# A change to a kernel

A Trainium2 kernel in raw Bass. Each change is traced through the code before it is run; then its result is given, and at the end why.

## The inputs

From the reference program:

~~~python
D_MODEL = 1024
BATCH = 1
SEQ = 256
DEPTH = 2
MIX_WIDTH = D_MODEL
N_MIXERS = 4
GROUP_WIDTH = MIX_WIDTH // N_MIXERS
N_GROUP_HEADS = 4
HEAD_DIM = GROUP_WIDTH // N_GROUP_HEADS
SHORT_CONV_WIDTH = 3
CHUNK = 128
IDX_HEADS = 4
IDX_DIM = 64
TOPK_MAX = 256
CONF_CONV_WIDTH = 31
Q_BLOCK = 128
ROPE_THETA = 10000.0
FFN_HIDDEN = -(-8 * D_MODEL // (3 * 256)) * 256
NORM_EPS = 1e-6
LN_EPS = 1e-5
NEG = -1e30
SPLIT_SIZES = (GROUP_WIDTH, GROUP_WIDTH, GROUP_WIDTH,
               GROUP_WIDTH, GROUP_WIDTH,
               GROUP_WIDTH, GROUP_WIDTH, GROUP_WIDTH,
               IDX_HEADS * IDX_DIM, IDX_DIM, IDX_HEADS,
               GROUP_WIDTH, GROUP_WIDTH)
IN_COLS = sum(SPLIT_SIZES)
DEPTH_2 = 1
GRID_W = 64
CTX_LEN = 256
D_MIX = D_MODEL
D_MLSTM = D_MIX // 2
MLSTM_HEADS = 4
MLSTM_DH = D_MLSTM // MLSTM_HEADS
QKV_BLOCK = 4
N_QKV_BLOCKS = D_MLSTM // QKV_BLOCK
CONV_K = 3
D_FOURIER = D_MIX - D_MLSTM
FOURIER_GROUPS = 4
D_IN_PROJ = 2 * D_MLSTM + D_FOURIER
def setup_inputs(seed=0):
    out = dict(first_inputs(seed))
    for name, value in second_inputs(seed + 1).items():
        if name != "x":
            out[name + "_2"] = value
    return out
def setup_inputs(seed=0):
    import zlib
    import numpy as np
    out = dict(_drawn_inputs(seed))
    spreads = {}
    factors = {'gmlp_ln_b': 3.81,
     'b_conf': 3.083,
     'g_post_ffn_2': 4.79,
     'mlstm_norm_w_2': 2.848,
     'b_router_group_2': 2.685,
     'b_router_expert_2': 5.661}
    for name, (base, spread) in spreads.items():
        noise = np.random.default_rng([zlib.crc32(name.encode()), seed]).standard_normal(out[name].shape)
        drawn = base * np.exp(spread * noise) if base else spread * noise
        out[name] = jnp.asarray(drawn.astype(out[name].dtype))
    for name, factor in factors.items():
        out[name] = (out[name] * factor).astype(out[name].dtype)
    return out
~~~

## The kernel

This version passes the check below. Parts that the changes do not touch are left out, as marked.

~~~python
from collections import deque
from contextlib import ExitStack
import numpy as np
import concourse.bass as bass
from concourse import mybir
F32, F32R, I32 = mybir.dt.float32, mybir.dt.float32r, mybir.dt.int32
ALU = mybir.AluOpType
ACT = mybir.ActivationFunctionType
AX = mybir.AxisListType
P = 128
T = 256
NT = T // P
D = 1024
KD = D // P
DEPTH = 2
# ... lines 16 to 33 left out
NE, EPG, NG = 16, 4, 4
DE = 512
CAP = 64
FIXED = 4
SORTED = NE - FIXED
OVER = 8
NCHUNK = NE + OVER
PASSES = [(0, 1), (2, 3), (6, 7), (4,), (8, 9), (5,), (10, 11), tuple(range(12, NE))] + [(c, c + 1) for c in range(NE, NCHUNK, 2)]
NPASS = len(PASSES)
MAIN = NPASS - OVER // 2
# ... lines 44 to 47 left out
HALVES = [(p, kind, h, e) for p in range(NPASS) for kind in range(3) for h in range(2) for e in range(len(PASSES[p]))]
EXTRA = 2
PLACES = EXTRA + 2 * RING
LENT_Y, LENT_A = (9,), (17, 18)
LENT = LENT_Y + LENT_A
LATE = (36, 37)
def homes():
    home, before, loads = {}, {}, {}
# ... lines 56 to 73 left out
HOME, BEFORE, LOADS = homes()
T_OFF, T_OVER = NE + OVER - FIXED, 2 * (NE + OVER - FIXED)
GRID_W, POS_BASE, ROPE_THETA = 64, 10000.0, 10000.0
# ... lines 77 to 87 left out
K_ID, K_COS, K_SIN = 0, P, P + 2 * HD
# ... lines 89 to 106 left out
N_SCRATCH = 13440
class Banks:
    def __init__(self):
        self.count, self.at = [0] * 8, {}
# ... lines 111 to 119 left out
    for bank, name in [
        (0, "tx1_00"), (1, "tx1_01"), (2, "tx1_10"), (3, "tx1_11"), (4, "vqi0"), (5, "vqi1"), (6, "kwi0"),
        (7, "kwi1"), (0, "da"), (1, "dg"), (2, "riT0"), (3, "riT1"), (4, "qk0"), (5, "qk1"), (2, "sc0a"),
        (0, "sc0b"), (3, "sc1a"), (6, "sc1b"), (7, "guv0"), (6, "guv1"), (1, "ab"), (4, "ac"), (5, "ah"),
        (2, "rqT0"), (3, "rqT1"), (6, "mix0"), (7, "mix1"), (4, "lg0a"), (2, "lg0b"), (5, "lg1a"), (6, "lg1b"), (7, "cvT"), (0, "ybT"),
        (0, "wo0"), (1, "wo1"), (2, "wo2"), (3, "wo3"), (4, "pT0"), (5, "pT1a"), (6, "pT1b"), (7, "cnT"),
# ... lines 126 to 197 left out
class Results:
    def __init__(self, filled, drained, plan, base):
        self.filled, self.drained, self.plan, self.base = filled, drained, plan, base
    def index(self, name, i):
        bank, n = self.plan.at[name]
        return bank, self.base[bank] + n + i
    def room(self, eng, name, i=0):
        bank, n = self.index(name, i)
        eng.wait_ge(self.drained[bank], n + 1)
    def done(self, ins, name):
        ins.then_inc(self.filled[self.plan.at[name][0]], 1)
    def ready(self, eng, name, i=0):
        bank, n = self.index(name, i)
        eng.wait_ge(self.filled[bank], n + 1)
    def moved(self, ins, name):
        ins.then_inc(self.drained[self.plan.at[name][0]], 1)
    def arrived(self, eng, name, i=0):
        bank, n = self.index(name, i)
        eng.wait_ge(self.drained[bank], n + 2)
# ... lines 217 to 231 left out
def build(nc, a, out):
    ctx = ExitStack()
    with ctx:
        placed = {}
        def sb(name, shape):
            placed[name] = -(-nc.sbuf_base // 32) * 32
            return ctx.enter_context(nc.sbuf_tensor(name, shape, F32))
        def rounded_place(name, of, at, *shape):
            return nc.alloc_sbuf_tensor_at(name, [P, *shape], F32R, offset=placed[of] + 4 * at)
        def sem(name):
            return ctx.enter_context(nc.semaphore(name))
        bank = [ctx.enter_context(nc.psum_tensor(f"bank{n}", [P, 512], F32)) for n in range(8)]
# ... lines 244 to 257 left out
        rstd = sb("rstd", [P, 8])
        half = sb("half", [P, 8])
# ... lines 260 to 334 left out
        gb = again.take(2, D)
# ... lines 336 to 357 left out
        count, start, key, order = again.take(NE), again.take(NE), again.take(SORTED), again.take(SORTED)
# ... lines 359 to 381 left out
        hidden_t = const[:, K_COS + DE:K_COS + 2 * DE].rearrange("p (j s) -> p j s", j=4)
# ... lines 383 to 385 left out
        tmp = Region(scratch, N_SCRATCH, ctx_at).take(4, 512)
# ... lines 387 to 392 left out
        squared = Region(scratch, N_SCRATCH, cb_at).take(NT, D)
# ... lines 394 to 433 left out
        ss_ready, rstd_ready, xn_ready = sem("ss_ready"), sem("rstd_ready"), sem("xn_ready")
# ... lines 435 to 446 left out
        x_ready, zeros_ready, pre_ready, act_ready = sem("x_ready"), sem("zeros_ready"), sem("pre_ready"), sem("act_ready")
# ... lines 448 to 453 left out
        half_in = [sem(f"half{n}_in") for n in range(PLACES + len(LENT) + len(LATE))]
        first_half = [sem(f"{w}_half_used") for w in ("gate", "up", "down")]
# ... lines 456 to 458 left out
        out_ready, out_stored = sem("out_ready"), sem("out_stored")
        block = ctx.enter_context(nc.Block())
        def layer_results(l):
            return Results(filled, drained, LAY, [l * n for n in LAY.count])
        M01, M23 = 32 * DEPTH, 16 * DEPTH
        sec = Results(filled, drained, SEC, [DEPTH * n for n in LAY.count])
        B1, B0 = NFB // 2, (NFB + 1) // 2
        @block.sync
        def _(sp):
# ... lines 468 to 470 left out
            for l in range(DEPTH):
# ... lines 472 to 476 left out
                def ada_part(b):
                    if b >= 2:
                        sp.wait_ge(ada_step, ADA_STEPS * l + 8 * (b - 1))
                    half = slice(2048 * (b % 2), 2048 * (b % 2 + 1))
                    if l == 0:
                        sp.dma_start(m[:, 0, half], a["w_ada"][b // 2, :, half]).then_inc(ada_in[b % 2], 16)
                    else:
                        for j in range(2):
                            sp.dma_start(m[:, b % 2, 2048 * j:2048 * (j + 1)],
                                         a["w_ada"][4 + b // 2 * 2 + j, :, half]).then_inc(ada_in[b % 2], 16)
# ... lines 487 to 539 left out
                if l == DEPTH - 1:
# ... lines 541 to 546 left out
            sp.wait_ge(ada_step, ADA_STEPS * DEPTH)
            for s in range(2):
                sp.dma_start(m[:, s, :], a["w_in_2"][s]).then_inc(m_in[s], 16)
            sp.wait_ge(block_used[1], B1 * DEPTH + 1)
            sp.dma_start(gfin, a["g_final"].partition_broadcast(P)).then_inc(pos_in, 16)
            sp.dma_start(pos.rearrange("p t d -> p (t d)"), a["pos"]).then_inc(pos_in, 16)
            sp.dma_start(gb.rearrange("p q d -> p (q d)"), a["g_post"].partition_broadcast(P)).then_inc(gains_in, 16)
            sp.wait_ge(drained[3], DEPTH * LAY.count[3] + 1)
# ... lines 555 to 563 left out
            def half_piece(expert, kind, h):
                at = slice(kind * 4096 + h * 2048, kind * 4096 + (h + 1) * 2048)
                return a["experts"][bass.ds(expert, 1), :, at].rearrange("a p n -> p (a n)")
            def load_half(q, expert):
                p, kind, h, e = HALVES[q]
# ... lines 569 to 572 left out
                if q in BEFORE:
                    used_p, used, used_h, _ = HALVES[BEFORE[q]]
                    if used_h == 0:
                        sp.wait_ge(first_half[used], used_p + 1)
                    else:
                        sec.ready(sp, (f"eG{used_p}", f"eU{used_p}", f"eD{used_p}1")[used])
                sp.dma_start(ring_half[HOME[q]], src).then_inc(half_in[HOME[q]], 16)
            def load_pass(p, experts):
                for q, (of, _, _, e) in enumerate(HALVES):
                    if of == p and q > LENT[-1]:
                        load_half(q, experts[e])
            def chosen_experts(p):
                return [sp.value_load(table_i[0:1, c - FIXED:c - FIXED + 1], min_val=0, max_val=NE - 1) for c in PASSES[p]]
            def load_first(*qs):
                for q in qs:
                    p, _, _, e = HALVES[q]
                    load_half(q, PASSES[p][e])
# ... lines 590 to 595 left out
            sp.wait_ge(x_ready, 4)
            load_first(*LENT_A)
            for p in range(FIXED // 2):
                load_pass(p, PASSES[p])
            sp.wait_ge(table_ready, 1)
            for p in range(FIXED // 2, MAIN):
                load_pass(p, chosen_experts(p))
            with sp.If(sp.value_load(table_i[0:1, T_OVER:T_OVER + 1], min_val=0, max_val=OVER) > 0):
# ... lines 604 to 612 stand in the diff
                for n, (lhsT, rhs) in enumerate(pairs):
                    ins = pe.matmul(out_, lhsT, rhs, start=first and n == 0, stop=last and n == len(pairs) - 1,
                                    skip_group_check=not (first and last))
                return ins
            def split_chain(out_, pairs, first=True, last=True):
                n = len(pairs)
                for i, ((xh, xl), (wh, wl)) in enumerate(pairs):
                    pe.matmul(out_, xh, wh, start=first and i == 0, stop=False, skip_group_check=True)
                    pe.matmul(out_, xh, wl, start=False, stop=False, skip_group_check=True)
                    ins = pe.matmul(out_, xl, wh, start=False, stop=last and i == n - 1, skip_group_check=True)
# ... lines 623 to 626 left out
            def modulation_sums(l, which):
# ... lines 628 to 631 left out
                for o in which:
# ... lines 633 to 635 left out
                    ins = pe.matmul(bank[5][:, col:col + P], acc[l][:, at:at + P], const[:, K_ONES:K_ONES + P],
# ... lines 637 to 640 left out
            for _ in range(10):
                pe.matmul(bank[7][:, 0:T], hT[:, 0, 0:P], hT[:, 0, :], start=True, stop=True)
            pe.wait_ge(ident_in, 16)
            for l in range(DEPTH):
                res = layer_results(l)
                def to(job):
                    return bank[LAY.at[job][0]]
                def transposes(name, ready):
                    for t in range(NT):
                        if l and name == "tx1":
                            modulation_sums(l - 1, range(12 + 4 * t, 16 + 4 * t))
                        if name == "tx2":
                            pe.wait_ge(tables_in, 16)
                            res.room(pe, "tx2_11")
                            unread(bank[7], (3, 2)[t])
# ... lines 656 to 663 left out
                def token_job(name, w, t):
# ... lines 665 to 667 left out
                    for k in range(KD):
                        n = min(P, (KD - k) * cols)
                        ins = pe.matmul(to(job)[:, 0:n], hT[:, k, t * P:(t + 1) * P], flat_w[:, k * cols:k * cols + n],
                                        start=k == 0, stop=k == KD - 1, skip_group_check=True)
# ... lines 672 to 683 left out
                def split_tokens(name, high, low, t):
                    wh, wl = split_view(high, low)
                    tok = slice(t * P, (t + 1) * P)
# ... lines 687 to 694 left out
                def whole_features(job, w, c0):
                    res.room(pe, job)
                    wk = w.rearrange("p (k n) -> p k n", k=KD)
                    for g in range(2):
                        at = slice(c0 + g * P, c0 + (g + 1) * P)
# ... lines 700 to 911 left out
            def to(job):
                return bank[SEC.at[job][0]]
# ... lines 914 to 1095 left out
            def rows_of_x(t):
# ... lines 1097 to 1099 left out
                pe.wait_ge(x_ready, 2 + t + 1)
# ... lines 1101 to 1107 left out
            def partial_logits(t):
# ... lines 1109 to 1111 left out
                for k in range(KD):
                    g = k % 4
                    ins = pe.matmul(to(f"rp{t}")[32 * g:32 * (g + 1), 0:P], w_all[:, k, :], xT[:, k, t * P:(t + 1) * P],
                                    start=k < 4, stop=k >= 4, skip_group_check=True)
# ... lines 1116 to 1123 left out
            unread(bank[6], 2)
# ... lines 1125 to 1130 left out
            unread(bank[4], 4)
# ... lines 1132 to 1136 left out
            sec.room(pe, "count")
            sec.done(chain(to("count")[:, 0:NE], [(ones, chosen[:, t, :]) for t in range(NT)]), "count")
# ... lines 1139 to 1155 left out
            def scatter(p, results=range(4), last=False):
                for n in results:
                    t, c = n // 2, n % 2
                    if p == 0:
                        sec.room(pe, f"ye{n}")
                    for part in range(2):
                        ins = pe.matmul(bank[n][:, :], choice_t[:, p % TURNS, t * P:(t + 1) * P],
                                        y2[:, part, c * 512:(c + 1) * 512], start=p == 0 and part == 0,
                                        stop=last and part == 1, skip_group_check=True)
                    if last:
                        sec.done(ins, f"ye{n}")
            def pieces_arrived(p, kind, h):
                for e in range(len(PASSES[p])):
                    q = HALVES.index((p, kind, h, e))
                    pe.wait_ge(half_in[HOME[q]], 16 * LOADS[q])
            def weights(p, kind, h, e):
                return ring_half[HOME[HALVES.index((p, kind, h, e))]]
            def parts(p):
                w = P // len(PASSES[p])
                return [(e, slice(e * w, (e + 1) * w)) for e in range(len(PASSES[p]))]
            def expert_product(p, kind, name):
                for h in range(2):
                    pieces_arrived(p, kind, h)
                    for k in range(4 * h, 4 * h + 4):
                        if p == 0 and kind == 0 and k % 2 == 0:
                            sec.arrived(pe, f"first{k // 2}")
                        for e, rows in parts(p):
                            ins = pe.matmul(to(name)[rows, :], xg[:, p % 2, k, rows],
                                            weights(p, kind, h, e)[:, (k - 4 * h) * 512:(k - 4 * h + 1) * 512],
                                            start=k == 0, stop=k == KD - 1, skip_group_check=True)
                    if h == 0:
# ... lines 1187 to 1206 stand in the diff
                    pe.wait_ge(sorted_ready, 1)
                for k in ks:
                    gather(f"eg{k}", k, 512, lambda t: choice_all[:, t, :])
            def expert_pass(p):
                if p >= FIXED // 2:
                    pe.wait_ge(xg_ready, sum(len(q) for q in PASSES[FIXED // 2:p + 1]))
# ... lines 1213 to 1216 left out
                if p:
                    sec.arrived(pe, f"eD{p - 1}1")
                    scatter(p - 1, (0, 1))
# ... lines 1220 to 1224 left out
                if p:
                    scatter(p - 1, (2, 3))
# ... lines 1227 to 1234 left out
            unread(bank[4], 2)
# ... lines 1236 to 1238 left out
            for p in range(MAIN):
                expert_pass(p)
            pe.wait_ge(table_ready, 1)
            with pe.If(pe.value_load(table_i[0:1, T_OVER:T_OVER + 1], min_val=0, max_val=OVER) > 0):
                pe.wait_ge(choice_ready, MAIN)
                transposed_choice(f"es{MAIN}", MAIN)
# ... lines 1245 to 1252 stand in the diff
                act.wait_ge(m_in[s], (M01, M01, M23)[s] + 16)
                if s == 0:
                    act.wait_ge(block_used[1], B1 * DEPTH + 1)
                for j in range(4):
                    at = slice(j * 1024, (j + 1) * 1024)
                    act.activation(high[:, at], m[:, s, at], ACT.Copy).then_inc(w2_hi, 1)
            act.wait_ge(half_ready, 1)
            for l in range(DEPTH):
                res = layer_results(l)
                def to(job):
                    return bank[LAY.at[job][0]]
                def copy(job, dst, src, func=ACT.Copy, last=True):
                    ins = act.activation(dst, src, func)
                    if last:
                        res.moved(ins, job)
                def squares(summed):
                    for t in range(NT):
                        summed(t)
                        act.activation(xn[:, t, :], x[:, t, :], ACT.Square, accum_out=ss[:, t:t + 1]).then_inc(ss_ready, 1)
                def rounded_in(dst, src, subs):
                    for n in subs:
                        at = slice(n * 1024, (n + 1) * 1024)
                        act.activation(dst[:, at], src[:, at], ACT.Copy).then_inc(in_hi, 1)
                if l == 0:
                    squares(lambda t: act.wait_ge(x_in[t], 16))
                else:
                    squares(lambda t: act.wait_ge(drained[2 * t + 1], l * LAY.count[2 * t + 1] + 1))
                for n in range(4):
                    t, b = n // 2, n % 2
                    part = (slice(None), slice(4 * b, 4 * b + 4), slice(t * P, (t + 1) * P))
# ... lines 1283 to 1302 left out
                def vqi_copy(t):
                    res.ready(act, f"vqi{t}")
                    copy(None, zi[:, t, 0:256], to(f"vqi{t}")[:, 256:512], last=False)
# ... lines 1306 to 1378 left out
                for b in range(NFB - 1):
# ... lines 1380 to 1386 left out
                    if l == DEPTH - 1 and b == 2:
                        act.wait_ge(ctx_in, 32)
                        for t in range(NT):
                            act.activation(ctx_junk[:, t, :], ctx_x[:, t, :], ACT.Square, accum_out=ss[:, 2 + t:3 + t])\
                                .then_inc(ss_ready, 1)
# ... lines 1392 to 1399 left out
            def to(job):
                return bank[SEC.at[job][0]]
# ... lines 1402 to 1404 left out
            for t in range(NT):
                layer_results(DEPTH - 1).arrived(act, f"y{2 * t + 1}")
                act.activation(junk[:, t, :], x[:, t, :], ACT.Square, accum_out=ss[:, t:t + 1]).then_inc(ss_ready, 1)
            for t in range(NT):
                act.wait_ge(x_ready, t + 1)
                act.wait_ge(ss_ready, 4 * DEPTH + 2 + t + 1)
                act.activation(junk[:, t, :], x[:, t, :], ACT.Square, accum_out=ss[:, t:t + 1]).then_inc(ss_ready, 1)
            act.wait_ge(ss_ready, 4 * DEPTH + 6)
            def modulated(name, dst, kind, row, high=None, pieces=range(4)):
# ... lines 1414 to 1416 left out
                for n in pieces:
# ... lines 1418 to 1422 left out
                    sec.moved(ins, f"{name}{n}")
# ... lines 1424 to 1437 left out
            for q in range(2):
                sec.ready(act, f"z{q}")
                sec.moved(act.activation(szT[:, 2 * q:2 * q + 2, :], to(f"z{q}")[:, :].rearrange("p (g t) -> p g t", g=2),
# ... lines 1441 to 1451 left out
            sec.moved(act.activation(gf[0:ROWS, :], to("gsum")[64:64 + ROWS, :], ACT.Copy), "gsum")
# ... lines 1453 to 1466 left out
            sec.moved(act.activation(emn, to("rT")[:, 4 * ROWS:6 * ROWS].rearrange("p (t r) -> p t r", t=NT), ACT.Exp,
# ... lines 1468 to 1470 left out
            for h in range(MH):
# ... lines 1472 to 1478 left out
                sec.moved(ins, f"rb{h}")
                if h == 1:
# ... lines 1481 to 1484 left out
                    for j in range(4):
                        act.activation(w_l[:, 3, j * D:(j + 1) * D], m[:, 1, j * D:(j + 1) * D], ACT.Copy).then_inc(wo_hi, 1)
            act.wait_ge(m_in[0], M01 + 32)
            for j in range(4):
                act.activation((wo_a, wo_b)[j // 2][:, j % 2, :], m[:, 0, j * D:(j + 1) * D], ACT.Copy).then_inc(wo_hi, 1)
            for p in range(2):
# ... lines 1491 to 1493 left out
                    ins = act.activation(hm[:, h, :], to(f"hT{p}")[:, g * T:(g + 1) * T], ACT.Identity,
                                         scale=prm2[:, C2_NORM + h:C2_NORM + h + 1])
                sec.moved(ins, f"hT{p}")
            for h in range(MH):
                act.wait_ge(y_ready, h + 1)
                act.activation(y_h[:, 4 + h, :], yT[:, h, :], ACT.Copy).then_inc(y_hi, 1)
            def result_squares(name, squares):
# ... lines 1501 to 1507 stand in the diff
            def row_squares(t):
                act.wait_ge(x_ready, 2 + t + 1)
                act.activation(squared[:, t, :], x[:, t, :], ACT.Square, accum_out=ss[:, t:t + 1]).then_inc(ss_ready, 1)
            def rounded_rows(t):
                act.wait_ge(rstd_ready, 4 * DEPTH + 8 + t + 1)
                act.activation(xn_h[:, t, :], x[:, t, :], ACT.Copy, scale=rstd[:, t:t + 1]).then_inc(xh_ready, 1)
# ... lines 1514 to 1525 left out
            def gathered(c):
# ... lines 1527 to 1531 left out
                sec.moved(ins, f"first{c}")
            def gathered_all(p):
                for k in GATHERED.get(p, ()):
                    sec.ready(act, f"eg{k}")
                    sec.moved(act.activation(xg_all[:, k, 0:PAIRS], to(f"eg{k}")[:, :], ACT.Identity, scale=modc[:, 3, k, 0:1],
                                             bias=modc[:, 2, k, 0:1]), f"eg{k}")
            def next_slots(p):
                w = P // len(PASSES[p])
                for e, c in enumerate(PASSES[p]):
# ... lines 1541 to 1544 left out
            def choices(name, p):
                sec.ready(act, name)
                sec.moved(act.activation(choice_t[:, p % TURNS, :].rearrange("p (t q) -> p t q", t=NT),
                                         to(name)[:, 0:2 * (P + 2 * WC)].rearrange("p (t c) -> p t c", t=NT)[:, :, 0:P], ACT.Copy),
                          name)
            def expert_pass(p):
                sec.ready(act, f"eG{p}")
                sec.moved(act.activation(hidden, to(f"eG{p}")[:, :], ACT.Silu), f"eG{p}")
                gathered_all(p)
                copy(f"eh{p}", hidden_t.rearrange("p j s -> p (j s)"), to(f"eh{p}")[:, :])
# ... lines 1555 to 1565 left out
                for c in range(2):
                    name = f"eD{p}{c}"
# ... lines 1568 to 1572 left out
            for p in range(MAIN):
                expert_pass(p)
            act.wait_ge(table_ready, 1)
            with act.If(act.value_load(table_i[0:1, T_OVER:T_OVER + 1], min_val=0, max_val=OVER) > 0):
                next_slots(MAIN)
                act.wait_ge(slot_ready, MAIN + 1)
                choices(f"es{MAIN}", MAIN)
                for p in range(MAIN, NPASS):
                    expert_pass(p)
            result_squares("ye", [xn2[:, n // 2, (n % 2) * 512:(n % 2 + 1) * 512] for n in range(4)])
        @block.vector
        def _(dve):
            dve.memset(half[:, :], -0.5).then_inc(half_ready, 1)
            dve.memset(hT[:, 0, :], 0.0).then_inc(warm_ready, 1)
            def rest_of_columns(s, high, subs=range(4)):
                for j in subs:
                    at = slice(j * 1024, (j + 1) * 1024)
                    dve.wait_ge(w2_hi, 4 * s + j + 1)
                    dve.tensor_tensor(w_l[:, s, at], m[:, s, at], f32(high[:, at]), ALU.subtract).then_inc(w2_lo, 1)
            def modulation(l):
                job, rows = layer_results(l), slice(0, 2 - l)
                got = bank[5][:, 0:2 * 2 * KD].rearrange("p (n k r) -> p n k r", n=2, k=KD)[:, :, :, rows]
# ... lines 1595 to 1599 left out
            for l in range(DEPTH):
# ... lines 1601 to 1604 left out
                def to(job):
                    return bank[LAY.at[job][0]]
                def col(c):
                    return prm[:, c:c + 1]
                def norm(n):
                    for t in range(NT):
                        dve.wait_ge(rstd_ready, 4 * l + 2 * n + t + 1)
                        dve.tensor_scalar(xn[:, t, :], x[:, t, :], rstd[:, t:t + 1], None, ALU.mult).then_inc(xn_ready, 1)
# ... lines 1613 to 1856 left out
                for b in range(NFB - 1):
# ... lines 1858 to 1869 left out
                    if l == DEPTH - 1 and b == 4:
                        for t in range(NT):
                            dve.wait_ge(rstd_ready, 4 * DEPTH + t + 1)
                            dve.tensor_scalar(ctx_x[:, t, :], ctx_x[:, t, :], rstd[:, 2 + t:3 + t], None, ALU.mult).then_inc(xn_ready, 1)
# ... lines 1874 to 1886 left out
            def to(job):
                return bank[SEC.at[job][0]]
# ... lines 1889 to 1891 left out
            def normed(count, src, dst, o):
                for t in range(NT):
                    dve.wait_ge(rstd_ready, 4 * DEPTH + count + t + 1)
                    dve.tensor_scalar(dst[:, t, :], src[:, t, :], rstd[:, o + t:o + t + 1], None, ALU.mult).then_inc(xn_ready, 1)
            modulation(1)
            dve.wait_ge(pos_in, 32)
            for t in range(NT):
                dve.wait_ge(rstd_ready, 4 * DEPTH + 2 + t + 1)
                S.then(dve.scalar_tensor_tensor(x[:, t, :], x[:, t, :], rstd[:, t:t + 1], gfin, ALU.mult, ALU.mult))
                dve.tensor_tensor(x[:, t, :], x[:, t, :], pos[:, t, :], ALU.add).then_inc(x_ready, 1)
            dve.wait_ge(x_ready, 2)
# ... lines 1903 to 1942 left out
            def scan(dst, src, op, start):
                S.did(dve.tensor_tensor_scan(dst[0:MH, :], src[0:MH, :], src[0:MH, :], start, op, ALU.bypass))
                b = slice(32, 32 + MH)
# ... lines 1946 to 1953 left out
            for p in range(2):
                dve.wait_ge(odd_ready, p + 1)
                rows, sums = yT[:, 4 + 2 * p:6 + 2 * p, :], to(f"fy{p}")[:, :].rearrange("p (g t) -> p g t", g=2)
                even, odd = sums[:, :, 1:FREQ - 1], f_odd[:, 2 * p:2 * p + 2, 1:FREQ - 1]
                dve.tensor_copy(rows[:, :, 0:FREQ:FREQ - 1], sums[:, :, 0:FREQ:FREQ - 1])
                dve.tensor_tensor(rows[:, :, 1:FREQ - 1], even, odd, ALU.add)
                sec.moved(dve.tensor_tensor(rows[:, :, T - 1:FREQ - 1:-1], even, odd, ALU.subtract), f"fy{p}")
            def weigh(h):
                dve.wait_ge(e_masked, 4 * h + 4)
                for d in range(2):
                    for n, job in enumerate((f"qk{h}a", f"qk{h}b")):
# ... lines 1965 to 1969 left out
                        if d == 1:
                            sec.moved(ins, job)
                        elif n == 1:
                            ins.then_inc(s_ready, 1)
            def combine(h):
                for d in range(2):
# ... lines 1976 to 1987 left out
                    sec.moved(ins, job)
# ... lines 1989 to 2001 left out
            for n in range(8):
                t, h = n // MH, n % MH
                part = h_rows[:, t, h * DH:(h + 1) * DH]
                ins = dve.tensor_scalar(part, part, bag[:, n, 0:1], rstd[:, n:n + 1], ALU.subtract, ALU.mult)
            ins.then_inc(hn_ready, 1)
            for h in range(MH):
                sec.arrived(dve, f"hT{h // 2}")
                S.then(dve.scalar_tensor_tensor(hm[:, h, :], actT[:, h, CTX:S2], prm2[:, C2_SKIP + h:C2_SKIP + h + 1], hm[:, h, :],
                                                ALU.mult, ALU.add))
                dve.tensor_tensor(yT[:, h, :], hm[:, h, :], szT[:, h, :], ALU.mult).then_inc(y_ready, 1)
                if h % 2:
                    for g in (h - 1, h):
                        dve.wait_ge(y_hi, g + 1)
# ... lines 2015 to 2030 stand in the diff
                S.did(dve.tensor_copy(pick_w[:, i, WC:WC + P], ident))
            for at in (0, P + WC):
                S.did(dve.tensor_scalar(pick_w[:, :, at:at + WC], ident[:, 0:PICKS * WC].rearrange("p (i c) -> p i c", i=PICKS), 0.0, None,
                                        ALU.mult))
            for i in range(PAIRS // P):
                S.did(dve.tensor_scalar(iota[:, i * P:(i + 1) * P], const[:, K_SLOT:K_SLOT + P], float(P * i), None, ALU.add))
            dve.wait_ge(router_in, 32)
            dve.wait_ge(out_half, 1)
            S.did(dve.memset(w_all[:, :, NG + NE:], 0.0))
            S.did(dve.tensor_reduce(w_sel, ident.rearrange("p (g c) -> p c g", g=4), AX.X, ALU.add))
            rank = const[:, K_RANK:K_RANK + EPG]
            S.then(dve.tensor_tensor(ties, rank.unsqueeze(1).to_broadcast([P, EPG, EPG]), rank.unsqueeze(2).to_broadcast([P, EPG, EPG]),
                                     ALU.is_gt))
            S.then(dve.tensor_scalar(ties, ties, -float(np.finfo(np.float32).tiny), None, ALU.mult))
            S.then(dve.tensor_tensor(w_all[:, :, 0:NG + NE], w_rt, modc[:, 3, :, 0:1].to_broadcast([P, KD, NG + NE]), ALU.mult))
            sec.ready(dve, "rc")
            sec.moved(dve.tensor_tensor(b_all, to("rc")[:, 0:NG + NE], b_rt, ALU.add), "rc")
            gated_add("wo", 6, 0, x_ready)
            def rest_of_rows_of_x(t):
                dve.wait_ge(xh_ready, t + 1)
                S.did(dve.scalar_tensor_tensor(xn_l[:, t, :], x[:, t, :], rstd[:, t:t + 1], f32(xn_h[:, t, :]), ALU.mult, ALU.subtract))
            rest_of_rows_of_x(0)
            copy("t2_11", xT[:, 4:8, P:2 * P], to("t2_11")[:, :].rearrange("p (k q) -> p k q", k=4))
            sec.arrived(dve, "rc")
            for t in range(NT):
                dve.wait_ge(rstd_ready, 4 * DEPTH + 8 + t + 1)
                sec.ready(dve, f"rt{t}")
                sec.moved(dve.scalar_tensor_tensor(logit[:, t].rearrange("p s e -> p (s e)"), to(f"rt{t}")[:, 0:NG + NE],
                                                   rstd[:, t:t + 1], b_all, ALU.mult, ALU.add), f"rt{t}")
# ... lines 2060 to 2080 left out
            sec.moved(dve.scalar_tensor_tensor(place_e, to("rank")[:, 0:2 * NE].rearrange("p (t e) -> p t e", t=NT), 1.0,
# ... lines 2082 to 2086 left out
            def slots(p, place):
                w = P // len(PASSES[p])
                for e, c in enumerate(PASSES[p]):
# ... lines 2090 to 2093 left out
            def weights(p):
                n, c = len(PASSES[p]), PASSES[p][0]
                for t in range(NT):
                    for part, src in enumerate((f32(comb_h[:, :, :]), comb_l)):
                        at = (1 - t) * (P + WC) + part
                        ins = dve.tensor_copy(pick_w[:, p % PICKS, at:at + 2 * n - 1:2], src[:, t, c:c + n])
                return ins
            def choose(p):
                slots(p, place)
                weights(p).then_inc(choice_ready, 1)
            def slot_weights(name, p):
                sec.ready(dve, name)
                w = P // len(PASSES[p])
                for e in range(len(PASSES[p])):
                    rows = slice(e * w, (e + 1) * w)
                    ins = dve.tensor_reduce(slot_w[rows, p % TURNS:p % TURNS + 1],
                                            to(name)[rows, P:P + 2 * WC].rearrange("p (t e n) -> p t e n", t=NT, e=4)[:, :, e, :],
                                            AX.XY, ALU.add)
                ins.then_inc(slot_ready, 1)
            def expert_hidden(p):
                sec.arrived(dve, f"eG{p}")
                sec.ready(dve, f"eU{p}")
                sec.moved(dve.tensor_tensor(hidden, hidden, to(f"eU{p}")[:, :], ALU.mult), f"eU{p}")
            def expert_rows(p):
                for c in range(2):
                    name = f"eD{p}{c}"
                    dve.wait_ge(y_rounded, 2 * p + c + 1)
                    at = slice(c * 512, (c + 1) * 512)
                    sec.moved(dve.scalar_tensor_tensor(y2[:, 1, at], to(name)[:, :], slot_w[:, p % TURNS:p % TURNS + 1],
                                                       f32(y2[:, 0, at]), ALU.mult, ALU.subtract), name)
            def expert_pass(p):
                if p + 2 < NPASS:
# ... lines 2126 to 2132 left out
            fixed = slice(0, FIXED)
# ... lines 2134 to 2143 left out
            weights(1).then_inc(first_weights, 1)
            sec.ready(dve, "count")
            sec.moved(dve.tensor_copy(count, to("count")[:, 0:NE]), "count")
            sec.arrived(dve, "count")
            S.then(dve.tensor_tensor_scan(start, count, count, 0.0, ALU.add, ALU.bypass))
            S.then(dve.tensor_tensor(start, start, count, ALU.subtract))
# ... lines 2150 to 2161 left out
            cand = slice(FIXED, NE)
            steps = const[:, K_SLOT:K_SLOT + NE]
            by_size = masked.rearrange("p t d e -> p (t d e)")[:, 0:SORTED * SORTED].rearrange("p (d e) -> p d e", d=SORTED)
            S.then(dve.scalar_tensor_tensor(key, count[:, cand], float(NE), const[:, K_RANK + FIXED:K_RANK + NE], ALU.mult, ALU.add))
# ... lines 2166 to 2171 left out
            S.then(dve.tensor_scalar(over_x, count, CAP + 0.5, None, ALU.is_gt))
            S.then(dve.memset(over_1, 0.0))
            S.then(dve.scalar_tensor_tensor(over_1[:, cand], order, 2.5, over_x[:, cand], ALU.is_lt, ALU.mult))
            S.then(dve.scalar_tensor_tensor(over_x, count, 2 * CAP + 0.5, over_x, ALU.is_gt, ALU.add))
            S.then(dve.scalar_tensor_tensor(over_x, count, 3 * CAP + 0.5, over_x, ALU.is_gt, ALU.add))
            S.then(dve.tensor_tensor(over_x, over_x, over_1, ALU.subtract))
            S.then(dve.tensor_scalar(small, count[:, cand], CAP / 2 + 0.5, None, ALU.is_gt))
# ... lines 2179 to 2192 left out
            def picked(dst, rows, values):
                n = rows.shape[1]
                part = masked[:, 0, 0:n, :]
                S.then(dve.tensor_tensor(part, rows, values.unsqueeze(1).to_broadcast([P, n, NE]), ALU.mult))
                S.then(dve.tensor_reduce(dst, part, AX.X, ALU.add))
            main_w, over_s = which[:, 0:SORTED, :], slice(SORTED, SORTED + OVER)
            for rows, at in ((main_w, slice(0, SORTED)), (over_w, over_s)):
                picked(table[:, at], rows, const[:, K_RANK:K_RANK + NE])
# ... lines 2201 to 2213 left out
            def picked_both(at, rows, values):
                n = rows.shape[1]
                for t in range(NT):
                    last = S.did(dve.tensor_tensor(masked[:, t, 0:n, :], rows, values[:, t, :].unsqueeze(1).to_broadcast([P, n, NE]),
                                                   ALU.mult))
                S.need(last)
# ... lines 2220 to 2226 left out
            split_weights(slice(FIXED, NCHUNK))
            choose(2)
            expert_rows(0)
            for p in range(1, MAIN):
                expert_pass(p)
            with dve.If(dve.value_load(table_i[0:1, T_OVER:T_OVER + 1], min_val=0, max_val=OVER) > 0):
                slot_weights(f"es{MAIN}", MAIN)
                for p in range(MAIN, NPASS):
                    expert_pass(p)
            gated_add("ye", 10, 1, out_ready)
        @block.gpsimd
        def _(pool):
            for n in range(8):
                pool.sem_inc(drained[n], 1)
            pool.sem_inc(block_used[1], 1)
            pool.wait_ge(half_ready, 1)
            def root(S, dst, src, n, scale, eps, ready):
                v = ms[:, dst:dst + n]
                settle(pool, passed)
# ... lines 2246 to 2249 left out
                pool.tensor_tensor(rstd[:, dst:dst + n], v, half[:, 0:n], ALU.pow).then_inc(ready, 1)
            def row_roots(S, count, o=0):
                for t in range(NT):
                    pool.wait_ge(ss_ready, count + t + 1)
                    root(S, o + t, ss[:, o + t:o + t + 1], 1, 1.0 / D, EPS, rstd_ready)
            for l in range(DEPTH):
# ... lines 2256 to 2285 left out
            S = Steps(pool, pool_step, DEPTH * POOL_STEPS)
            N = 4 * DEPTH
# ... lines 2288 to 2290 left out
            pool.wait_ge(x_ready, 2)
# ... lines 2292 to 2302 left out
            def rest_of_out(n):
                s, j = 1 - n // 4, n % 4
                high = w_l[:, 3, j * D:(j + 1) * D] if s else (wo_a, wo_b)[j // 2][:, j % 2, :]
                pool.wait_ge(wo_hi, n + 2)
                at = slice(j * D, (j + 1) * D)
# ... lines 2308 to 2323 left out
            def result_root(count):
                for t in range(NT):
                    pool.wait_ge(ss_ready, N + count + 2 * t + 2)
# ... lines 2327 to 2333 left out
def constants():
# ... lines 2335 to 2356 left out
    rows = T // GRID_W
# ... lines 2358 to 2424 left out
~~~

## The check

Each version is built for the chip and then run in the instruction-level simulator with its race detector on. The run must end, and the outputs must be finite and agree with the reference within bounds. A version can fail by a data race, a semaphore race, a deadlock, NaN or inf, wrong values, a read of memory that it has not written, or a refusal by the build. The simulator fills memory that was never written with NaN and refuses most reads of bytes that still belong to an earlier tile.

## Change 1, to the kernel above

~~~diff
--- before.py
+++ after.py
@@ -604,9 +604,11 @@
                 for p in range(MAIN, NPASS):
                     load_pass(p, chosen_experts(p))
             for t in range(NT):
-                sp.wait_ge(out_ready, 2 * t + 2)
-                sp.dma_start(out[t * P:(t + 1) * P, :], x[:, t, :]).then_inc(out_stored, 16)
-            sp.wait_ge(out_stored, 16 * NT)
+                for c in range(2):
+                    half = slice(c * 512, (c + 1) * 512)
+                    sp.wait_ge(out_ready, 2 * t + c + 1)
+                    sp.dma_start(out[t * P:(t + 1) * P, half], x[:, t, half]).then_inc(out_stored, 16)
+            sp.wait_ge(out_stored, 16 * 2 * NT)
         @block.tensor
         def _(pe):
             def chain(out_, pairs, first=True, last=True):
@@ -1187,20 +1189,35 @@
                         ins.then_inc(first_half[kind], 1)
                 sec.done(ins, name)
             def expert_down(p):
-                for h in range(2):
-                    pieces_arrived(p, 2, h)
+                pieces_arrived(p, 2, 0)
+                for c in range(2):
+                    sec.room(pe, f"eD{p}{c}")
+                    for j in (0, 1):
+                        for e, rows in parts(p):
+                            ins = pe.matmul(to(f"eD{p}{c}")[rows, :], hidden_t[:, j, rows],
+                                            weights(p, 2, 0, e)[:, j * D + c * 512:j * D + (c + 1) * 512],
+                                            start=j == 0, stop=False, skip_group_check=True)
+                ins.then_inc(first_half[2], 1)
+                if p == MAIN - 1:
+                    for e, rows in parts(p):
+                        q = HALVES.index((p, 2, 1, e))
+                        pe.wait_ge(half_in[HOME[q]], 16 * LOADS[q])
+                        for c in range(2):
+                            for j in (2, 3):
+                                ins = pe.matmul(to(f"eD{p}{c}")[rows, :], hidden_t[:, j, rows],
+                                                weights(p, 2, 1, e)[:, (j - 2) * D + c * 512:(j - 2) * D + (c + 1) * 512],
+                                                start=False, stop=j == 3, skip_group_check=True)
+                            if e == len(PASSES[p]) - 1:
+                                sec.done(ins, f"eD{p}{c}")
+                else:
+                    pieces_arrived(p, 2, 1)
                     for c in range(2):
-                        if h == 0:
-                            sec.room(pe, f"eD{p}{c}")
-                        for j in (2 * h, 2 * h + 1):
+                        for j in (2, 3):
                             for e, rows in parts(p):
                                 ins = pe.matmul(to(f"eD{p}{c}")[rows, :], hidden_t[:, j, rows],
-                                                weights(p, 2, h, e)[:, (j - 2 * h) * D + c * 512:(j - 2 * h) * D + (c + 1) * 512],
-                                                start=j == 0, stop=j == 3, skip_group_check=True)
-                        if h:
-                            sec.done(ins, f"eD{p}{c}")
-                    if h == 0:
-                        ins.then_inc(first_half[2], 1)
+                                                weights(p, 2, 1, e)[:, (j - 2) * D + c * 512:(j - 2) * D + (c + 1) * 512],
+                                                start=False, stop=j == 3, skip_group_check=True)
+                        sec.done(ins, f"eD{p}{c}")
             def gathered(p):
                 ks = GATHERED.get(p, ())
                 if len(ks):
@@ -1245,8 +1262,10 @@
                 for p in range(MAIN, NPASS):
                     expert_pass(p)
                 sec.arrived(pe, f"eD{NPASS - 1}1")
+            sec.arrived(pe, f"eD{MAIN - 1}0")
+            scatter(NPASS - 1, (0,), last=True)
             sec.arrived(pe, f"eD{MAIN - 1}1")
-            scatter(NPASS - 1, last=True)
+            scatter(NPASS - 1, (1, 2, 3), last=True)
         @block.scalar
         def _(act):
             def rounded_columns(s, high):
@@ -1501,7 +1520,7 @@
                 for n in range(4):
                     sec.ready(act, f"{name}{n}")
                     act.activation(squares[n], bank[n][:, :], ACT.Square, accum_out=ss[:, n:n + 1]).then_inc(ss_ready, 1)
-            result_squares("wo", [tmp[:, n, :] for n in range(4)])
+            result_squares("wo", [squared[:, n // 2, (n % 2) * 512:(n % 2 + 1) * 512] for n in range(4)])
             def of_rows(t, b):
                 copy(f"t2_{t}{b}", xT[:, 4 * b:4 * b + 4, t * P:(t + 1) * P],
                      to(f"t2_{t}{b}")[:, :].rearrange("p (k q) -> p k q", k=4))
@@ -2015,16 +2034,16 @@
                         dve.tensor_tensor(y_l[:, g, :], yT[:, g, :], f32(y_h[:, 4 + g, :]), ALU.subtract).then_inc(y_lo, 1)
             def gated_add(name, count, q, done):
                 halves = [slice(c * 512, (c + 1) * 512) for c in range(2)]
+                for n in range(4):
+                    sec.ready(dve, f"{name}{n}")
+                    sec.moved(dve.tensor_tensor(tmp[:, n, :], bank[n][:, :], gb[:, q, halves[n % 2]], ALU.mult), f"{name}{n}")
                 for t in range(NT):
                     dve.wait_ge(rstd_ready, 4 * DEPTH + count + t + 1)
                     for c in range(2):
                         n = 2 * t + c
-                        sec.moved(dve.scalar_tensor_tensor(tmp[:, n, :], bank[n][:, :], rstd[:, t:t + 1], gb[:, q, halves[c]],
-                                                           ALU.mult, ALU.mult), f"{name}{n}")
-                    for c in range(2):
-                        n = 2 * t + c
                         sec.arrived(dve, f"{name}{n}")
-                        ins = dve.tensor_tensor(x[:, t, halves[c]], x[:, t, halves[c]], tmp[:, n, :], ALU.add)
+                        ins = dve.scalar_tensor_tensor(x[:, t, halves[c]], tmp[:, n, :], rstd[:, t:t + 1], x[:, t, halves[c]],
+                                                       ALU.mult, ALU.add)
                         if done is out_ready or c:
                             ins.then_inc(done, 1)
             for i in range(PICKS):
~~~

### Trace

1. Hunks in order.
- Sync tail: the output store goes from 2 DMAs to 4 half-row DMAs. It touches `out_ready`, `out_stored`, `x`.
- `expert_down`: the h loop is unrolled, and for `p == MAIN - 1` the second half runs expert by expert. It touches the `eD` banks, `half_in`, `first_half[2]`.
- PE tail: the last `scatter` is split into result 0 and results 1 to 3, with a new wait on `eD{MAIN-1}0`.
- ACT: the junk output of the "wo" squares moves from `tmp` to `squared`.
- DVE `gated_add`: the PSUM reads are taken before the `rstd_ready` wait, into `tmp`, and the scale moves into the add.

2. Sync tail. For "ye", `done is out_ready` holds, so all four adds increment `out_ready`: t=0,c=0 gives 1, then 2, 3, 4. The waits `2 * t + c + 1` are 1, 2, 3, 4. Only the DVE increments in the printed lines, one instruction per half, and half n is finished when value n+1 is reached. `out_stored` gets 4 × 16 = 64, and the wait is 16·2·2 = 64. Each slice is [128, 512] on both sides. The name `half` becomes local to the sync function, whose printed lines use it only inside `ada_part`, where it is assigned locally.

3. `expert_down`, ordinary pass, such as p=0 with two experts of 64 rows. First half: c=0 waits `room`, then j=0 has start=True and j=1 start=False. c=1 does the same, and the last matmul increments `first_half[2]`. Second half: `pieces_arrived(p, 2, 1)`, then j=2, 3 with stop at 3, then `done` for each c. The weight offsets `(j - 2) * D` are 0 and 1024 within a 2048-column half. This is the old sequence.

4. `expert_down` at p = MAIN-1. PASSES has eight main tuples, so MAIN = 8, p = 7, four experts, 32 rows each: rows 0:32, 32:64, 64:96, 96:128. Is a partial sum cleared by interleaving? All start=True matmuls are at j=0, in the first half, and each covers its own quadrant. The second half only adds.
Does `done` fire too soon for c=0? It is attached at e=3, c=0, j=3, after e=0..2 have written both banks. The Trainium skill on TensorE states that matmuls complete in program order, so the c=0 signal follows every quadrant of bank c=0. Each expert's piece is awaited on `half_in[HOME[q]]` with `16 * LOADS[q]` before its matmuls. The ring reuse wait on `eD{p}1` still covers all second-half reads, since that signal is the last matmul.

5. PE tail. Result n=0 means t=0, c=0, so it reads `y2[:, part, 0:512]` and `choice_t`. `expert_rows` attaches `moved` of `eD70` to the DVE write of `y2[:, 1, 0:512]`, after `wait_ge(y_rounded, 2 * p + c + 1)`, which the rounded half at part 0 precedes. If the overflow branch ran, `arrived` on `eD{NPASS-1}1` already came first. Results 2 and 3 need both columns and come after `eD71`. n=1 reads columns 512:1024 and also comes after. `choice_t` for the pass is an ACT write; the placing of its call in a main pass is left out.

6. "wo" squares now write `squared`, at `cb_at` in the scratch. What is live there at that moment, and whether it overlaps `tmp` at `ctx_at`, is in lines left out. No finding rests on it. The old destination had to change because the DVE now writes `tmp` before ACT has finished.

7. `gated_add` operands. The `tensor_tensor` has one PSUM and one SBUF input. The `scalar_tensor_tensor` has two SBUF tensors and a [128,1] scalar. Both are legal. Each add waits `sec.arrived` for its `tmp` half and `rstd_ready` for its scalar. The algebra y·g·rstd + x is unchanged.

8. The moved PSUM read. The old DVE read was `scalar_tensor_tensor(tmp, bank[n], rstd...)`, after `dve.wait_ge(rstd_ready, 4 * DEPTH + count + t + 1)`. `rstd_ready` comes from GpSimd's `result_root`, which waits `ss_ready, N + count + 2 * t + 2`, and `ss_ready` is raised by ACT's `activation(squares[n], bank[n][:, :], ACT.Square, ...)`. So the removed position held the order: ACT reads bank n, then DVE reads bank n.
In the new order, the DVE does `sec.ready(dve, f"{name}{n}")` and reads `bank[n]`. ACT does `sec.ready(act, f"{name}{n}")` and reads `bank[n]`. Both wait for the same `filled[n]` count, and neither waits for the other.

9. First trip, n=0, "wo": when PE completes `wo0`, both engines are released on bank 0, all 128 partitions, all 512 columns. ACT needs several hundred ns for 512 elements and so does the DVE, so the accesses can overlap. For n=1, 2, 3 both again meet at each fill. The "ye" call repeats this on banks 0 to 3, where the last three are filled close together.
Is a read against a read harmless? The Trainium skill on PSUM says it is not: ScalarE and VectorE reading the same bank and quadrant at once raises the collision error, and colliding readers mostly get wrong data. Different banks would be clean, but both walk n = 0, 1, 2, 3 in the same order.

10. A second effect: `sec.moved` is on a DVE instruction that no longer follows the `rstd_ready` wait, so `drained[n]` no longer implies that ACT has read bank n. Could PE refill the bank under ACT? `rows_of_x(t)` waits `x_ready, 2 + t + 1`, which lies behind `rstd_ready` for t. With t=0 that covers banks 0 and 1, not 2 and 3. Which banks the next jobs take is left out, so this stays possible only.

11. Weighing. The stores, `expert_down` and the split scatter hold up. The missing order between the ACT and DVE reads of banks 0 to 3 is visible, occurs first at "wo", and rests on no hidden line. Whether the detector reports two reads as a bank conflict is the main uncertainty. The early `drained` signal may be a second route to the same class of fault. The forecast is a PSUM bank conflict between the ACT squares and the DVE products.

Verdict before the run: it fails with a data race (chance of passing: 36 in 100).

### Result

The version failed with a data race.

~~~text
PsumBankConflict: PSUM bank conflict (core 0): Activation READ(bank0) and the earlier DVE READ(bank0) both use PSUM bank 0, partitions 0-31, and nothing orders them: the earlier instruction is DVE instruction #1002 and engine Activation is only synchronized with DVE instructions through #985.
Prior Instruction I-8547 : DVE TensorTensor wait:S[filled0]>=19 out=[dt.float32@scratch_set+6160:[[13440, 128], [1, 512]]] in=[dt.float32@bank0_set:[[512, 128], [1, 512]], dt.float32@scratch_set:[[13440, 128], [1, 512]]] op=AluOpType.mult  update:S[drained0]++1
Current Instruction I-5995 : ACT Activation wait:S[filled0]>=19 out=[dt.float32@scratch_set+2048:[[13440, 128], [1, 512]], dt.float32@ss_set:[[4, 128], [1, 1]]] in=[dt.float32@bank0_set:[[512, 128], [1, 512]], 0, 1, 0] func=ActivationFunctionType.Square  update:S[ss_ready]++1
~~~

## Trying a fix

Steps 8 and 9 found this: `I-8547` is the early DVE product and `I-5995` the ACT square, both released by `filled0` at 19 on `bank0`. The DVE read must follow the ACT square through `ss_ready`; then `drained` covers both reads, for "wo" and "ye".

~~~diff
--- before.py
+++ after.py
@@ -2033,8 +2033,9 @@
                         dve.wait_ge(y_hi, g + 1)
                         dve.tensor_tensor(y_l[:, g, :], yT[:, g, :], f32(y_h[:, 4 + g, :]), ALU.subtract).then_inc(y_lo, 1)
-            def gated_add(name, count, q, done):
+            def gated_add(name, count, summed, q, done):
                 halves = [slice(c * 512, (c + 1) * 512) for c in range(2)]
                 for n in range(4):
                     sec.ready(dve, f"{name}{n}")
+                    dve.wait_ge(ss_ready, 4 * DEPTH + summed + n + 1)
                     sec.moved(dve.tensor_tensor(tmp[:, n, :], bank[n][:, :], gb[:, q, halves[n % 2]], ALU.mult), f"{name}{n}")
                 for t in range(NT):
@@ -2065,5 +2066,5 @@
             sec.ready(dve, "rc")
             sec.moved(dve.tensor_tensor(b_all, to("rc")[:, 0:NG + NE], b_rt, ALU.add), "rc")
-            gated_add("wo", 6, 0, x_ready)
+            gated_add("wo", 6, 6, 0, x_ready)
             def rest_of_rows_of_x(t):
                 dve.wait_ge(xh_ready, t + 1)
@@ -2253,5 +2254,5 @@
                 for p in range(MAIN, NPASS):
                     expert_pass(p)
-            gated_add("ye", 10, 1, out_ready)
+            gated_add("ye", 10, 12, 1, out_ready)
         @block.gpsimd
         def _(pool):
~~~

ACT's wait for `4 * DEPTH + 6` fixes the base for "wo"; four result squares and two `row_squares` put "ye" at 12. Each wait then counts the square of its own bank, and the ACT squares wait for no such product, so no cycle appears. The risks are an increment of `ss_ready` in a left-out line and the new `squared` destination at "wo", whose earlier users are left out. The printed counts agree, which favours a pass. Chance of passing: 77 in 100.

The patched version passed the check.

The pass confirms that the added `ss_ready` wait orders the two reads for "wo" and "ye", and that bases 6 and 12 are right as far as the check goes; the patched version was not run on a chip. It cures the fault. The `sec.ready` left beside the wait adds nothing, since ACT's square already follows the fill. Given up is a product that starts at the fill; the product still precedes the `rstd_ready` wait. The other hunks passed only together.

## Why change 1 failed

The deciding rule is on the Trainium skill's PSUM page: two engines may not access one PSUM bank and quadrant at the same time, two reads included. Before the change, the `rstd_ready` wait stood ahead of the DVE read and, through GpSimd's `ss_ready` wait, put ACT's square first; the `root` call between them is likely in left-out lines. The fault could show in silicon too: that page reports status 1004 and mostly wrong data for overlapping ScalarE and VectorE reads.

The trace in hindsight. Steps 8 and 9 decided it, and both hold. The result settles step 11's doubt whether the detector reports two reads. Step 10's second effect, a `drained` signal that no longer covers ACT's read, is absent from the patched version, because the DVE read that raises it now follows the square. Whether it would have bitten in the failing version was not run. Step 6, the choice rows in step 5 and the next users of the banks in step 10 rested on left-out lines.

To carry over. When a change moves a PSUM read above a wait, check which other engine's accesses to that bank the wait ordered, reads included: two engines released by the same fill count, with nothing else ordering them, can collide in one bank and quadrant even when both only read.
